# Two-layer gated convolution trunk with modulation, Strassen-style matmuls and layer norms

A Trainium2 kernel in Tile, and a series of changes to it. Each change is traced through the code, then its result is given.

The kernel runs two mixer layers over 2048 rows: a modulated input projection, a causal convolution (31 taps in layer one, 3 in layer two), gating, an output projection and a layer norm. Input projections use seven-product block multiplication, and each projection operand is split into a high and a low `F32R` part; TensorE keeps program order, VectorE and ScalarE evacuate and, with GpSimd, split and convolve. A software clock interleaves the streams: each `tick` runs some convolution steps, advances the given generators once, and then runs the deferred jobs that are due. Tiles share slots by tag, notably 56 of `u`, 5 of `w` and two PSUM banks of `tp`, which the statistics, norm and column transposes all use. `load` issues every DMA behind the last one of chain `w`, and the flag `held[0]` keeps `statistics` off the `tp` banks while `a_norm` holds both.

## The inputs

The reference program's inputs, by name, type and shape:

~~~text
x: float32 [1, 2048, 1024]
c: float32 [1, 1024]
ada_w: float32 [2, 1024, 3072]
ada_b: float32 [2, 3072]
a_w_in: float32 [1, 1024, 3072]
a_b_in: float32 [1, 3072]
a_conv_w: float32 [1, 31, 1024]
a_conv_b: float32 [1, 1024]
a_ln_g: float32 [1, 1024]
a_ln_b: float32 [1, 1024]
a_w_out: float32 [1, 1024, 1024]
a_b_out: float32 [1, 1024]
b_w_in: float32 [1, 1024, 4096]
b_conv_w: float32 [1, 3, 1024]
b_w_out: float32 [1, 1024, 1024]
post_ln_g: float32 [2, 1024]
post_ln_b: float32 [2, 1024]
~~~

## The kernel

This version passes the check below.

~~~python
from collections import deque
from contextlib import ExitStack
import concourse.bass as bass
import concourse.tile as tile
from concourse import mybir
from concourse.masks import make_identity
from concourse._compat import with_exitstack
F32 = mybir.dt.float32
F32R = mybir.dt.float32r
AF = mybir.ActivationFunctionType
ALU = mybir.AluOpType
PSUM = bass.MemoryType.PSUM
DRAM = bass.MemoryType.DRAM
P = 128
D = 1024
S = 2048
K = D // P
KH = K // 2
T = 512
NT = T // P
NQ = S // T
KA = 31
KB = 3
HA = KA // 2
DEPTH = 2
ALPHA = (2.0 * DEPTH) ** 0.25
EPS = 1e-5
BOOST = 100000
BUFS = dict(u=56, raw=4, s=1, w=5, ta=8, hin=1, xk=2, xs=1, pt=1, acc=3, tv=2, uf=6)
BANKS = dict(mm=4, tp=2, conv=2)
RATE = dict(a=3.2, b=3.4, o=1)
LAG = 8
LEAD = 3
@with_exitstack
def hybrid_trunk(ctx, tc, x, c, ada_w, ada_b, a_w_in, a_b_in, a_conv_w, a_conv_b,
                 a_ln_g, a_ln_b, a_w_out, a_b_out, b_w_in, b_conv_w, b_w_out,
                 post_ln_g, post_ln_b, out):
    nc = tc.nc
    pool = lambda name, bufs=1, **kw: ctx.enter_context(tc.tile_pool(name=name, bufs=bufs, **kw))
    const = pool("const")
    dram = pool("dram", space=DRAM)
    sb = pool("sb")
    psum = pool("psum", space=PSUM)
    def st(tag, shape, name, dtype=F32):
        return sb.tile(shape, dtype, tag=tag, bufs=BUFS[tag], name=name)
    def bank(tag, name):
        return psum.tile([P, T], F32, tag=tag, bufs=BANKS[tag], name=name)
    chains = {}
    def load(dst, src, chain="w"):
        with ExitStack() as order:
            for key in {"w", chain}:
                if key in chains:
                    order.enter_context(tc.issue_after(chains[key]))
            chains[chain] = nc.sync.dma_start(dst, src).ins
    def store(dst, src):
        nc.sync.dma_start(dst, src)
    late = []
    def store_late(dst, src, then=None):
        late.append((dst, src, then))
    def flush(after=None):
        with ExitStack() as order:
            if after is not None:
                order.enter_context(tc.issue_after(after.ins))
            for dst, src, _ in late:
                nc.scalar.dma_start(dst, src)
        for *_, then in late:
            if then is not None:
                then()
        late.clear()
    urgent = lambda: tc.high_priority(offset=BOOST)
    def matmul(*args, **kw):
        return tc.keep_in_program_order(nc.tensor.matmul(*args, **kw))
    def transpose(*args):
        return tc.keep_in_program_order(nc.tensor.transpose(*args))
    clock = [0]
    waiting = []
    def defer(ticks, job):
        waiting.append((clock[0] + ticks, job))
    due_taps = [0.0]
    def tick(taps, *gens):
        clock[0] += 1
        due_taps[0] += taps
        conv_steps(int(due_taps[0]))
        due_taps[0] -= int(due_taps[0])
        for gen in gens:
            next(gen, None)
        due = [job for at, job in waiting if at <= clock[0]]
        waiting[:] = [w for w in waiting if w[0] > clock[0]]
        for job in due:
            job()
    ident = const.tile([P, P], F32, name="ident")
    make_identity(nc, ident)
    ones = const.tile([P, P], F32, name="ones")
    nc.vector.memset(ones, 1.0)
    mhalf = const.tile([P, 1], F32, name="mhalf")
    nc.gpsimd.memset(mhalf, -0.5)
    half_col = const.tile([P, 1], F32, name="half_col")
    nc.vector.memset(half_col, 0.5)
    col = {}
    cols = lambda v: v.rearrange("(j p) -> j p", p=P)
    first = [("c", cols(c[0]), K),
             ("ada_b0", cols(ada_b[0]), 3 * K)]
    second = [("ada_b1", cols(ada_b[1]), 3 * K),
              ("b_in", cols(a_b_in[0]), 3 * K),
              ("conv_b", cols(a_conv_b[0]), K),
              ("ln_g", cols(a_ln_g[0]), K),
              ("ln_b", cols(a_ln_b[0]), K),
              ("wb", b_conv_w[0].rearrange("k (j p) -> (k j) p", p=P), KB * K)]
    wa = a_conv_w[0].rearrange("k (j p) -> (k j) p", p=P)
    half = KA * K // 2
    def place_columns(ct, g):
        o = 0
        for key, ap, m in g:
            col[key] = ct[:, o:o + m]
            o += m
    rows_in = {}
    def load_rows(gi, g):
        rt = st("acc", [P, P], f"rt{gi}")
        o = 0
        for key, ap, m in g:
            load(rt[o:o + m, :], ap)
            o += m
        return rt
    def load_columns(gi, g, ct=None):
        n = sum(r[2] for r in g)
        rt = rows_in.pop(gi) if gi in rows_in else load_rows(gi, g)
        pt = bank("conv", f"ptc{gi}")
        transpose(pt[:, :n], rt[:n, :], ident[:n, :n])
        if ct is None:
            ct = const.tile([P, n], F32, name=f"cols{gi}")
        nc.vector.tensor_copy(ct, pt[:, :n])
        place_columns(ct, g)
    second_columns = const.tile([P, sum(r[2] for r in second)], F32, name="second_columns")
    place_columns(second_columns, second)
    load_columns(0, first)
    cond = const.tile([P, K], F32, name="cond")
    nc.scalar.activation(cond, col["c"], AF.Silu)
    w1 = const.tile([P, KA, K], F32, name="w1")
    w2 = const.tile([P, HA + 1, K], F32, name="w2")
    taps_1 = [("wa0", wa[:half], half)]
    taps_2 = [("wa1", wa[half:], KA * K - half)]
    def tap_tables():
        flat = w1.rearrange("p k e -> p (k e)")
        load_columns(2, taps_1, flat[:, :half])
        load_columns(3, taps_2, flat[:, half:])
        nc.vector.tensor_copy(w2[:, 0], w1[:, 0])
        nc.vector.tensor_tensor(w2[:, 1:], w1[:, 2::2], w1[:, 1::2], op=ALU.add)
    dt_ = lambda shape, name: dram.tile(shape, F32, name=name)
    h_dram = [dt_([P, 2, HA + S // 2], f"h_dram{e}") for e in range(K)]
    z_dram = dt_([NQ, K, P, T], "z_dram")
    acc_dram = dt_([NQ, K, P, T], "acc_dram")
    cc_dram = dt_([NQ, K, P, T], "cc_dram")
    x1_dram = dt_([NQ, NT, P, D], "x1_dram")
    gb_dram = dt_([2, P, T], "gb_dram")
    w_dram = [dt_([2, K, P, 2, T], f"w_dram{l}") for l in range(2)]
    zero = const.tile([P, HA], F32, name="zero")
    nc.gpsimd.memset(zero, 0.0)
    def zero_windows():
        for e in range(K):
            for hf in range(2):
                store(h_dram[e][:, hf, :HA], zero)
    quarters = lambda ap: ap.rearrange("(s m two) d -> s two m d", s=2, two=2)
    def rows_of(ap, q, t):
        return quarters(ap)[q // 2, q % 2][t * P:(t + 1) * P]
    def split(src, hi, lo, eng=None):
        nc.scalar.copy(hi, src)
        (eng or nc.gpsimd).tensor_tensor(lo, src, hi.bitcast(F32), op=ALU.subtract)
    def u_tile(src, name, eng=None):
        hi = st("u", [P, T], name + "h", F32R)
        lo = st("u", [P, T], name + "l", F32R)
        split(src, hi, lo, eng)
        return hi, lo
    UN = ("b11", "b21", "t1", "t2", "b22", "t3", "t4")
    def u_columns(xk, hf, k, su, bu, name):
        pt = bank("tp", f"ptx{name}{hf}_{k}")
        for t in range(NT):
            transpose(pt[:, t * P:(t + 1) * P], xk[:, t], ident)
        f = st("uf", [P, T], f"uf{name}{hf}_{k}")
        with urgent():
            nc.scalar.activation(f, pt, AF.Identity, scale=su(k), bias=bu(k))
        return f
    def u_block(src, sc, hf, k, su, bu, name, tag):
        xk = st(tag, [P, NT, P], f"xk{name}{hf}_{k}")
        load(xk, quarters(src)[sc, hf][:, k * P:(k + 1) * P]
             .rearrange("(t p) j -> p t j", p=P), "u")
        return u_columns(xk, hf, k, su, bu, name)
    def u_first(U, fs, name):
        with urgent():
            U["b11"].append(u_tile(fs[0], name + "b11"))
            U["b21"].append(u_tile(fs[1], name + "b21"))
    def u_second(U, f0, f1, name):
        (b11, b21), (b12, b22) = f0, f1
        tt = lambda o, a, b: nc.vector.tensor_tensor(o, a, b, op=ALU.subtract)
        with urgent():
            tt(b11, b12, b11)
            U["t1"].append(u_tile(b11, name + "t1", nc.vector))
            U["b22"].append(u_tile(b22, name + "b22"))
            tt(b11, b22, b11)
            U["t2"].append(u_tile(b11, name + "t2"))
            tt(b12, b22, b12)
            U["t3"].append(u_tile(b12, name + "t3"))
            t4 = st("uf", [P, T], f"{name}t4")
            tt(t4, b21, b11)
            U["t4"].append(u_tile(t4, name + "t4", nc.vector))
    def u_stages(U, f0s, f1s, name):
        tt = lambda o, a, b: nc.vector.tensor_tensor(o, a, b, op=ALU.subtract)
        pairs = [(*f0, *f1) for f0, f1 in zip(f0s, f1s)]
        eng = lambda i: nc.vector if i % 2 else nc.gpsimd
        t4s = []
        def add(key, i, src):
            U[key].append(u_tile(src, f"{name}{i}{key}", eng(i)))
        with urgent():
            for i, (b11, b21, b12, b22) in enumerate(pairs):
                tt(b11, b12, b11)
                add("t1", i, b11)
            for i, (b11, b21, b12, b22) in enumerate(pairs):
                tt(b11, b22, b11)
                add("t2", i, b11)
            for i, (b11, b21, b12, b22) in enumerate(pairs):
                tt(b12, b22, b12)
                t4s.append(st("uf", [P, T], f"{name}t4_{i}"))
                tt(t4s[i], b21, b11)
            for i, (b11, b21, b12, b22) in enumerate(pairs):
                add("b22", i, b22)
            for i, (b11, b21, b12, b22) in enumerate(pairs):
                add("t3", i, b12)
            for i, (b11, b21, b12, b22) in enumerate(pairs):
                add("t4", i, t4s[i])
    kept = {}
    PARTS = (1, 2, 5, 6, 3, 7, 4)
    class Pair:
        def __init__(self, w, key, c0, c1, sc, U, before, after):
            self.w, self.key, self.c0, self.c1, self.sc = w, key, c0, c1, sc
            self.U, self.before, self.after = U, before, after
            self.name = f"{key[0]}{key[1]}_{sc}"
            self.parts, self.t, self.banks = {}, {}, {}
            self.gen = None
            self.adds = (nc.gpsimd, nc.gpsimd)
            self.tags = dict(x="mm", y="mm", z="mm")
        def part(self, p):
            if self.gen is None:
                self.gen = self.make()
            while p not in self.parts:
                next(self.gen)
            return self.parts[p]
        def make(self):
            if self.key in kept:
                for n, p in enumerate(PARTS):
                    wt = st("w", [P, 2, KH, P], f"w{self.name}_{p}", F32R)
                    load(wt.bitcast(F32), kept[self.key][n])
                    self.parts[p] = wt
                    yield
                return
            keep = kept[self.key] = dt_([7, P, 2, KH, P], f"kept{self.name}")
            def blocks(j, c):
                raw = st("raw", [P, K, P], f"raw{self.name}_{j}")
                load(raw, self.w[:, c:c + P].rearrange("(k p) j -> p k j", p=P))
                raw = raw.rearrange("p (i b) j -> p b i j", b=2)
                return raw[:, 0], raw[:, 1]
            a11, a12 = blocks(0, self.c0)
            tt, tt2 = (eng.tensor_tensor for eng in self.adds)
            for n, p in enumerate(PARTS):
                if p == 5:
                    a21, a22 = blocks(1, self.c1)
                    s = st("s", [P, KH, P], f"s{self.name}")
                src = s if p in (5, 6, 3) else None
                if p == 1:
                    src = a11
                elif p == 2:
                    src = a12
                elif p == 5:
                    tt(s, a21, a22, op=ALU.add)
                elif p == 6:
                    tt(s, s, a11, op=ALU.subtract)
                elif p == 3:
                    tt2(s, a12, s, op=ALU.subtract)
                elif p == 7:
                    tt2(a11, a11, a21, op=ALU.subtract)
                    src = a11
                else:
                    src = a22
                wt = st("w", [P, 2, KH, P], f"w{self.name}_{p}", F32R)
                split(src, wt[:, 0], wt[:, 1])
                store_late(keep[n], wt.bitcast(F32))
                self.parts[p] = wt
                yield
        BANK = {1: "x", 6: "x", 7: "x", 4: "x", 2: "y", 5: "z", 3: "z"}
        BLOCK = {1: "b11", 2: "b21", 3: "b22", 4: "t4", 5: "t1", 6: "t2", 7: "t3"}
        def mm(self, p, i):
            b = self.BANK[p]
            if b not in self.banks:
                self.banks[b] = bank(self.tags[b], f"p{b}{self.name}")
            ps, wt = self.banks[b], self.part(p)
            uh, ul = self.U[self.BLOCK[p]][i]
            first = p in (1, 2, 5)
            start, stop = first and i == 0, i == KH - 1
            matmul(ps, wt[:, 0, i], uh, start=start, stop=False,
                             skip_group_check=not first)
            matmul(ps, wt[:, 0, i], ul, start=False, stop=False,
                             skip_group_check=not first)
            matmul(ps, wt[:, 1, i], uh, start=False, stop=stop,
                             skip_group_check=not first)
        def evacuate(self, p):
            t, bk = self.t, self.banks
            scale, bias0, bias1 = self.before
            def snap(key, b, scale, bias):
                t[key] = st("ta", [P, T], f"{key}{self.name}")
                if bias is None:
                    done = nc.scalar.copy(t[key], bk[b])
                else:
                    done = nc.scalar.activation(t[key], bk[b], AF.Identity, scale=scale, bias=bias)
                flush(done)
            def add(key, b, scale):
                if scale == 1.0:
                    nc.vector.tensor_tensor(t[key], bk[b], t[key], op=ALU.add)
                else:
                    nc.vector.scalar_tensor_tensor(out=t[key], in0=bk[b], scalar=scale, in1=t[key],
                                                   op0=ALU.mult, op1=ALU.add)
            with urgent():
                if p == 1:
                    snap("c11", "x", scale, bias0)
                elif p == 6:
                    snap("c12", "x", scale, bias0)
                elif p == 5:
                    snap("c22", "z", 1.0, bias1)
                elif p == 2:
                    add("c11", "y", scale)
                    self.after(self, "c11")
                elif p == 3:
                    add("c12", "z", scale)
                    self.after(self, "c12")
                elif p == 7:
                    add("c22", "x", 1.0)
                    self.after(self, "c22")
                else:
                    self.after(self, "c21")
    def product(pair, p, ks=range(KH)):
        for i in ks:
            pair.mm(p, i)
            if i == KH - 1:
                pair.evacuate(p)
    def order_of(n, first=0):
        seq = []
        for p in range(first, n - 3):
            seq += [(p, 3), (p + 1, 1), (p, 7), (p + 1, 2), (p + 1, 5), (p, 4), (p + 1, 6)]
        c, a, b = n - 3, n - 2, n - 1
        return seq + [(c, 3), (a, 1), (c, 7), (b, 1), (c, 4)] + [
            (a, 2), (b, 2), (a, 5), (a, 6), (a, 3), (b, 5), (b, 6), (b, 3),
            (a, 7), (b, 7), (a, 4), (b, 4)]
    mod0 = const.tile([P, KH, 2, 2], F32, name="mod0")
    su0 = lambda k: mod0[:, k // 2, 1, k % 2:k % 2 + 1]
    bu0 = lambda k: mod0[:, k // 2, 0, k % 2:k % 2 + 1]
    ab0 = const.tile([P, 2, K], F32, name="ab0")
    nc.vector.tensor_copy(ab0[:, 0], col["ada_b0"][:, :K])
    nc.vector.tensor_scalar(ab0[:, 1], col["ada_b0"][:, K:2 * K], 1.0, None, op0=ALU.add)
    def modulation_a(i):
        pm = bank("conv", f"pm{i}")
        raws = []
        for j in range(K):
            raw = st("u", [P, 2, 2 * P], f"adak{i}_{j}")
            load(raw, ada_w[0, j * P:(j + 1) * P, :2 * D].rearrange("p (m d) -> p m d", m=2)
                 [:, :, 2 * i * P:(2 * i + 2) * P])
            raws.append(raw)
        acc = raws[0]
        with urgent():
            nc.vector.tensor_scalar(acc, acc, cond[:, :1], None, op0=ALU.mult)
            for j in range(1, 4):
                nc.vector.scalar_tensor_tensor(out=acc, in0=raws[j], scalar=cond[:, j:j + 1],
                                               in1=acc, op0=ALU.mult, op1=ALU.add)
        for m in range(2):
            for b in range(2):
                o = m * 2 + b
                for j in range(4, K):
                    matmul(pm[:, o:o + 1], raws[j][:, m, b * P:(b + 1) * P],
                           cond[:, j:j + 1], start=(j == 4), stop=False)
                matmul(pm[:, o:o + 1], acc[:, m, b * P:(b + 1) * P], ones[:, :1],
                       start=False, stop=True)
        with urgent():
            for m in range(2):
                nc.vector.tensor_tensor(mod0[:, i, m], pm[:, 2 * m:2 * m + 2],
                                        ab0[:, m, 2 * i:2 * i + 2], op=ALU.add)
    sh1 = const.tile([P, K], F32, name="sh1")
    sc1 = const.tile([P, K], F32, name="sc1")
    def ada_sum(l, m, h, res):
        o = m * D + h * T
        acc = res[l, m, h] = st("uf", [P, T], f"ada{l}_{m}_{h}")
        for kk in range(0, K, 2):
            raw = st("raw", [P, 2, T], f"adaw{l}_{m}_{h}_{kk}")
            load(raw, ada_w[l, kk * P:(kk + 2) * P, o:o + T].rearrange("(j p) n -> p j n", p=P),
                 "back")
            for j in range(2):
                nc.scalar.activation(raw[:, j], raw[:, j], AF.Identity,
                                     scale=cond[:, kk + j:kk + j + 1])
            if kk == 0:
                nc.gpsimd.tensor_tensor(acc, raw[:, 0], raw[:, 1], op=ALU.add)
            else:
                for j in range(2):
                    nc.gpsimd.tensor_tensor(acc, acc, raw[:, j], op=ALU.add)
            yield
    def modulation_b(m, h, acc):
        mod = (sh1, sc1)[m]
        pm = bank("tp", f"pmb{m}_{h}")
        for j in range(4):
            matmul(pm[:, j:j + 1], acc[:, j * P:(j + 1) * P], ones[:, :1], start=True, stop=True)
        o = m * K + h * 4
        nc.vector.scalar_tensor_tensor(out=mod[:, h * 4:(h + 1) * 4], in0=pm[:, :4],
                                       scalar=float(m), in1=col["ada_b1"][:, o:o + 4],
                                       op0=ALU.add, op1=ALU.add)
    def fold_gate(l, h, w_out, acc, bias=None):
        sl = slice(h * T, (h + 1) * T)
        grow = st("uf", [P, T], f"grow{l}_{h}")
        load(grow, ada_b[l:l + 1, 2 * D + h * T:2 * D + (h + 1) * T].broadcast_to([P, T]), "back")
        pg = bank("tp", f"pg{l}_{h}")
        matmul(pg, ones, acc, start=True, stop=True)
        nc.vector.tensor_tensor(grow, pg, grow, op=ALU.add)
        nc.gpsimd.tensor_scalar(grow, grow, 1.0 / ALPHA, None, op0=ALU.mult)
        if bias is not None:
            row = st("uf", [P, T], f"gb{l}_{h}")
            load(row, bias[0:1, sl].broadcast_to([P, T]), "back")
            nc.gpsimd.tensor_tensor(row, row, grow, op=ALU.mult)
            store_late(gb_dram[h], row)
        for k in range(K):
            w = st("raw", [P, 2, T], f"wf{l}_{h}_{k}")
            load(w[:, 1], w_out[k * P:(k + 1) * P, sl], "back")
            nc.gpsimd.tensor_tensor(w[:, 1], w[:, 1], grow, op=ALU.mult)
            wr = w.bitcast(F32R)
            split(w[:, 1], wr[:, 0], wr[:, 1])
            store_late(w_dram[l][h, k], w)
            yield
    todo = deque()
    ready = {}
    stats = {}
    carry = const.tile([P, K], F32, name="carry")
    nc.gpsimd.memset(carry, 0.0)
    negb = const.tile([P, K], F32, name="negb")
    def conv_a(e, sc):
        R = HA + 1
        tiles = {}
        even = lambda r: tiles["h"][:, 0, r:r + T]
        odd = lambda r: tiles["h"][:, 1, r + 1:r + 1 + T]
        both = lambda r: tiles["xs"][:, r:r + T]
        name = f"{sc}_{e}"
        def mac(out, src, w, acc, op=ALU.add):
            nc.vector.scalar_tensor_tensor(out=tiles[out], in0=src, scalar=w, in1=tiles[acc],
                                           op0=ALU.mult, op1=op)
        def begin():
            h = tiles["h"] = st("hin", [P, 2, HA + T], f"h{name}")
            nc.sync.dma_start(h, h_dram[e][:, :, sc * T:sc * T + HA + T])
            a = tiles["a"] = bank("conv", f"pca{name}")
            b = tiles["b"] = bank("conv", f"pcb{name}")
            nc.scalar.activation(b, odd(0), AF.Identity, scale=w1[:, 1, e:e + 1])
            lead = tiles["lead"] = st("tv", [P, T], f"lead{name}")
            nc.scalar.activation(lead, even(0), AF.Identity, scale=w1[:, 0, e:e + 1])
            for r in range(1, LEAD):
                part = st("tv", [P, T], f"part{name}_{r}")
                nc.scalar.activation(part, even(r), AF.Identity, scale=w1[:, 2 * r, e:e + 1])
                nc.gpsimd.tensor_tensor(lead, lead, part, op=ALU.add)
            xs = tiles["xs"] = st("xs", [P, HA + T], f"xs{name}")
            nc.gpsimd.tensor_tensor(xs, h[:, 0], h[:, 1], op=ALU.add)
        def tap_e(r):
            mac("a", even(r), w1[:, 2 * r, e:e + 1], "lead" if r == LEAD else "a")
        def tap_o(r):
            mac("b", odd(r), w1[:, 2 * r + 1, e:e + 1], "b")
        def turn():
            pt = tiles["t"] = st("pt", [P, 1 + T], f"pt{name}")
            nc.gpsimd.tensor_copy(pt[:, :1], carry[:, e:e + 1])
            nc.scalar.copy(pt[:, 1:], tiles["b"])
            nc.gpsimd.tensor_copy(carry[:, e:e + 1], pt[:, T:])
        def out_even():
            y = tiles["y0"] = st("acc", [P, T], f"acc0{name}")
            nc.vector.scalar_tensor_tensor(out=y, in0=tiles["a"],
                                           scalar=col["conv_b"][:, e:e + 1],
                                           in1=tiles["t"][:, :T], op0=ALU.add, op1=ALU.add)
            given(y, 2 * sc)
        def both_less():
            nc.vector.scalar_tensor_tensor(out=tiles["a"], in0=tiles["a"],
                                           scalar=negb[:, e:e + 1], in1=tiles["t"][:, 1:],
                                           op0=ALU.add, op1=ALU.add)
            b = tiles["b"] = bank("conv", f"pcd{name}")
            nc.scalar.activation(b, both(R // 2), AF.Identity, scale=w2[:, R // 2, e:e + 1])
        def tap_s(r):
            if r < R // 2:
                mac("a", both(r), w2[:, r, e:e + 1], "a", ALU.subtract if r == 0 else ALU.add)
            else:
                mac("b", both(r), w2[:, r, e:e + 1], "b")
        def out_odd():
            y = st("acc", [P, T], f"acc1{name}")
            nc.scalar.copy(y, tiles["b"])
            nc.vector.tensor_tensor(y, tiles["a"], y, op=ALU.add)
            given(y, 2 * sc + 1)
        def given(y, q):
            store(acc_dram[q, e], y)
            defer(LAG, lambda: statistics(e, q, y))
        todo.append(begin)
        evens, odds = deque(range(LEAD, R)), deque(range(1, R - 1))
        order = [odds.popleft(), odds.popleft()]
        todo.extend(lambda r=r: tap_o(r) for r in order)
        while evens or odds:
            if evens:
                todo.append(lambda r=evens.popleft(): tap_e(r))
            if odds:
                todo.append(lambda r=odds.popleft(): tap_o(r))
        todo.insert(len(todo) - 1, turn)
        todo.append(out_even)
        todo.append(both_less)
        for r in range(R // 2):
            todo.append(lambda r=r: tap_s(r))
            if r:
                todo.append(lambda r=r: tap_s(R // 2 + r))
        todo.append(out_odd)
    emitted = [0] * NQ
    held = [False]
    def release():
        held[0] = False
    def statistics(e, q, acc):
        if held[0]:
            defer(1, lambda: statistics(e, q, acc))
            return
        emitted[q] += 1
        if q not in stats:
            stats[q] = const.tile([P, NT, K, 6], F32, tag="s6", bufs=3, name=f"s6{q}")
        pt = bank("tp", f"pl{q}_{e}")
        for t in range(NT):
            transpose(pt[:, t * P:(t + 1) * P], acc[:, t * P:(t + 1) * P], ident)
        with urgent():
            for t in range(NT):
                nc.vector.bn_stats(stats[q][:, t, e, :], pt[:, t * P:(t + 1) * P])
    def conv_steps(n):
        for _ in range(min(n, len(todo))):
            todo.popleft()()
    w_in_a, w_in_b = a_w_in[0], b_w_in[0]
    half_b = const.tile([P, 2, K], F32, name="half_b")
    windows = set()
    def after_ag(e, sc):
        def window(pair, key, hf):
            store_late(h_dram[e][:, hf, HA + sc * T:HA + (sc + 1) * T], pair.t[key],
                       lambda: windows.add((e, sc, hf)))
        def after(pair, key):
            t = pair.t
            hb = half_b[:, 1, e:e + 1]
            if key == "c22":
                flush(nc.scalar.activation(t["c22"], t["c22"], AF.Tanh, scale=0.5, bias=hb))
                nc.vector.scalar_tensor_tensor(out=t["c22"], in0=t["c22"], scalar=1.0, in1=t["c12"],
                                               op0=ALU.add, op1=ALU.mult)
                window(pair, "c22", 1)
            elif key == "c21":
                t["c21"] = st("ta", [P, T], f"c21{pair.name}")
                flush(nc.scalar.activation(t["c21"], pair.banks["x"], AF.Tanh, scale=0.5, bias=hb))
                nc.vector.scalar_tensor_tensor(out=t["c21"], in0=t["c21"], scalar=1.0, in1=t["c11"],
                                               op0=ALU.add, op1=ALU.mult)
                window(pair, "c21", 0)
        return after
    def after_zz(e, sc):
        def after(pair, key):
            t = pair.t
            hf = int(key in ("c12", "c22"))
            if key == "c21":
                t["c21"] = st("ta", [P, T], f"c21{pair.name}")
                flush(nc.scalar.activation(t["c21"], pair.banks["x"], AF.Silu,
                                           bias=col["b_in"][:, 2 * K + e + 1:2 * K + e + 2]))
            else:
                flush(nc.scalar.activation(t[key], t[key], AF.Silu))
            store_late(z_dram[sc * 2 + hf, e + int(key in ("c21", "c22"))], t[key])
        return after
    def pairs_a(sc, U):
        bias = lambda m, e: col["b_in"][:, m * K + e:m * K + e + 1]
        res = []
        for e in range(K):
            res.append(Pair(w_in_a, ("a", e), e * P, D + e * P, sc, U,
                            (0.5, half_b[:, 0, e:e + 1], None), after_ag(e, sc)))
            if e % 2:
                f = e - 1
                res.append(Pair(w_in_a, ("z", f), 2 * D + f * P, 2 * D + e * P, sc, U,
                                (1.0, bias(2, f), bias(2, e)), after_zz(f, sc)))
        return res
    def a_norm(q, gs):
        assert emitted[q] == K
        flush()
        held[0] = True
        mv = const.tile([P, 2, NT], F32, tag="mvn", bufs=2, name=f"mv{q}")
        sb_ = const.tile([P, 2, NT], F32, tag="sbn", bufs=2, name=f"sb{q}")
        with urgent():
            for t in range(NT):
                nc.vector.bn_aggr(mv[:, :, t], stats[q][:, t])
            nc.gpsimd.tensor_scalar(sb_[:, 1], mv[:, 1], EPS, None, op0=ALU.add)
            nc.gpsimd.tensor_tensor(sb_[:, 0], sb_[:, 1], mhalf.broadcast_to([P, NT]), op=ALU.pow)
            nc.vector.scalar_tensor_tensor(out=sb_[:, 1], in0=mv[:, 0], scalar=-1.0, in1=sb_[:, 0],
                                           op0=ALU.mult, op1=ALU.mult)
        rows = []
        for i in range(2):
            pt = bank("tp", f"pb{q}_{i}")
            with urgent():
                for t in range(NT):
                    transpose(pt[:, t * P:(t + 1) * P],
                                        sb_[:, i, t:t + 1].broadcast_to([P, P]), ident)
            rows.append(pt)
        yield
        for e in range(K):
            v = st("uf", [P, T], f"v{q}_{e}")
            load(v, acc_dram[q, e], "n")
            zz = st("uf", [P, T], f"zz{q}_{e}")
            load(zz, z_dram[q, e], "n")
            with urgent():
                nc.vector.tensor_tensor(v, rows[0], v, op=ALU.mult)
                nc.vector.tensor_tensor(v, rows[1], v, op=ALU.add)
                nc.scalar.activation(v, v, AF.Silu, scale=col["ln_g"][:, e:e + 1],
                                     bias=col["ln_b"][:, e:e + 1])
                nc.vector.tensor_tensor(v, v, zz, op=ALU.mult)
                gs.append(u_tile(v, f"ga{q}_{e}"))
            yield
        defer(5, release)
    def b_gate(q, gs):
        for e in range(K):
            v = st("uf", [P, T], f"vb{q}_{e}")
            load(v, cc_dram[q, e], "n")
            with urgent():
                gs.append(u_tile(v, f"gb{q}_{e}", nc.vector if e % 2 else nc.gpsimd))
    def row_tiles(name, src):
        ts = []
        for h in range(2):
            r = st("u", [P, T], f"{name}_{h}")
            load(r, src(h), "r")
            ts.append(r)
        return ts
    def out_rows(q, l):
        wide = lambda ap: (lambda h: ap[:, h * T:(h + 1) * T].broadcast_to([P, T]))
        rows = [row_tiles(f"g{l}_{q}", wide(post_ln_g[l:l + 1, :])),
                row_tiles(f"b{l}_{q}", wide(post_ln_b[l:l + 1, :]))]
        if l == 0:
            rows.append(row_tiles(f"gb{q}", lambda h: gb_dram[h]))
        return rows
    def mixer_out(q, l, gs, rows, fs=None):
        g, b, *gb = rows
        mid = lambda t: x1_dram[q, t]
        ends = [(lambda t, ap=ap: rows_of(ap, q, t)) for ap in (x, out)]
        src, dst = ((ends[0], mid), (mid, ends[1]))[l]
        rts, s6s, late_ = {}, [], deque()
        def residual(t, h):
            rt = rts[t, h] = st("ta", [P, T], f"r{l}_{q}_{t}_{h}")
            load(rt, src(t)[:, h * T:(h + 1) * T], "r")
            if l == 0:
                with urgent():
                    nc.gpsimd.tensor_tensor(rt, rt, gb[0][h], op=ALU.add)
            if h == 0:
                s6s.append(const.tile([P, 2, 6], F32, tag="s6o", bufs=5, name=f"s6{l}_{q}_{t}"))
        def finish(t, rs, mv):
            eng = nc.gpsimd if l == 0 else nc.vector
            nb = const.tile([P, 1], F32, tag="nb", bufs=6, name=f"nb{l}_{q}_{t}")
            nc.vector.scalar_tensor_tensor(out=nb, in0=mv[:, 0:1], scalar=-1.0, in1=rs,
                                           op0=ALU.mult, op1=ALU.mult)
            for h in range(2):
                r = rts[t, h]
                eng = nc.gpsimd if (t + h) % 2 else nc.vector
                nc.scalar.activation(r, r, AF.Identity, scale=rs, bias=nb)
                eng.tensor_tensor(r, r, g[h], op=ALU.mult)
                eng.tensor_tensor(r, r, b[h], op=ALU.add)
                store(dst(t)[:, h * T:(h + 1) * T], r)
            if l == 0:
                defer(6 if q % 2 else 9, lambda: columns(t))
        def columns(t):
            for h in range(2):
                pt = bank("tp", f"ptx{q}_{t}_{h}")
                for j in range(4):
                    transpose(pt[:, j * P:(j + 1) * P], rts[t, h][:, j * P:(j + 1) * P], ident)
                with urgent():
                    for j in range(4):
                        k = h * 4 + j
                        nc.scalar.activation(fs[k][:, t * P:(t + 1) * P],
                                             pt[:, j * P:(j + 1) * P], AF.Identity,
                                             scale=sc1[:, k:k + 1], bias=sh1[:, k:k + 1])
        def evacuate(t, h):
            r = rts[t, h]
            with urgent():
                nc.vector.tensor_tensor(r, pss[t], r, op=ALU.add)
                nc.vector.bn_stats(s6s[t][:, h, :], r)
                if h == 1:
                    mv = const.tile([P, 2], F32, tag="mv", bufs=6, name=f"mv{l}_{q}_{t}")
                    nc.vector.bn_aggr(mv, s6s[t])
                    rs = const.tile([P, 1], F32, tag="rs", bufs=6, name=f"rs{l}_{q}_{t}")
                    nc.gpsimd.tensor_scalar(rs, mv[:, 1:2], EPS / ALPHA ** 2, None, op0=ALU.add)
                    nc.gpsimd.tensor_tensor(rs, rs, mhalf, op=ALU.pow)
                    finish(t, rs, mv)
        for t in range(NT):
            residual(t, 0)
        yield
        for h in range(2):
            pss = [bank("mm", f"po{l}_{q}_{h}_{t}") for t in range(NT)]
            ws = {}
            ks = [[k] for k in range(K)]
            if h == 1 and (l == 0 or q == NQ - 1):
                ks[4:] = [[4, 5, 6, 7]]
            for group in ks:
                for k in group:
                    ws[k] = st("w", [P, 2, T], f"wr{l}_{q}_{h}_{k}", F32R)
                    load(ws[k].bitcast(F32), w_dram[l][h, k])
                for t in range(NT):
                    for k in group:
                        sl = slice(t * P, (t + 1) * P)
                        (gh, gl), wt = gs[k], ws[k]
                        matmul(pss[t], gh[:, sl], wt[:, 0], start=(k == 0), stop=False)
                        matmul(pss[t], gh[:, sl], wt[:, 1], start=False, stop=False)
                        matmul(pss[t], gl[:, sl], wt[:, 0], start=False, stop=(k == K - 1))
                    if group[-1] == K - 1:
                        evacuate(t, h)
                    if len(group) > 1:
                        yield
                if h == 0 and group[0] >= 4:
                    residual(group[0] - 4, 1)
                if len(group) == 1:
                    yield
    halo_b = const.tile([P, 2, K], F32, name="halo_b")
    nc.gpsimd.memset(halo_b, 0.0)
    cc_tiles, gates = {}, {}
    def after_cv(e, sc):
        wbc = lambda k: col["wb"][:, k * K + e:k * K + e + 1]
        def conv(pair, hbs):
            for hf in range(2):
                nc.gpsimd.tensor_copy(hbs[hf][:, :1], halo_b[:, hf, e:e + 1])
                nc.gpsimd.tensor_copy(halo_b[:, hf, e:e + 1], hbs[hf][:, T:T + 1])
            for hf in range(2):
                views = [hbs[hf][:, 1:1 + T], hbs[1 - hf][:, hf:hf + T], hbs[hf][:, :T]]
                cc = cc_tiles[e, sc, hf] = st("ta", [P, T + 1], f"cc{pair.name}_{hf}")[:, :T]
                nc.scalar.activation(cc, views[0], AF.Identity, scale=wbc(2))
                for k in (1, 0):
                    nc.vector.scalar_tensor_tensor(out=cc, in0=views[2 - k], scalar=wbc(k),
                                                   in1=cc, op0=ALU.mult, op1=ALU.add)
            for job in gates.pop((e, sc), ()):
                job()
        def after(pair, key):
            t = pair.t
            if key == "c22":
                hb = t["hb1"] = st("ta", [P, T + 1], f"hb1{pair.name}")
                nc.gpsimd.tensor_tensor(hb[:, 1:], t["c12"], t["c22"], op=ALU.mult)
            elif key == "c21":
                hb = st("ta", [P, T + 1], f"hb0{pair.name}")
                nc.vector.tensor_tensor(hb[:, 1:], pair.banks["x"], t["c11"], op=ALU.mult)
                conv(pair, (hb, t["hb1"]))
        return after
    def after_zb(e, sc):
        def after(pair, key):
            t = pair.t
            seen = t.setdefault("seen", set())
            seen.add(key)
            def once_there(job):
                if (e, sc, 1) in cc_tiles:
                    job()
                else:
                    gates.setdefault((e, sc), []).append(job)
            def gate(hf, src, eng):
                def job():
                    cc = cc_tiles[e, sc, hf]
                    eng.tensor_tensor(cc, src, cc, op=ALU.mult)
                once_there(job)
            def done(hf):
                once_there(lambda: store_late(cc_dram[sc * 2 + hf, e], cc_tiles[e, sc, hf]))
            if key in ("c11", "c12"):
                flush(nc.scalar.activation(t[key], t[key], AF.Silu))
            if key == "c12":
                gate(0, t["c11"], nc.gpsimd)
                gate(1, t["c12"], nc.gpsimd)
            if key == "c22":
                gate(1, t["c22"], nc.gpsimd)
            if key == "c21":
                gate(0, pair.banks["x"], nc.vector)
                done(0)
            if key in ("c12", "c22") and {"c12", "c22"} <= seen:
                done(1)
        return after
    def pairs_b(sc, U):
        res = []
        for e in range(K):
            res.append(Pair(w_in_b, ("c", e), D + e * P, 2 * D + e * P, sc, U,
                            (1.0, None, None), after_cv(e, sc)))
            res.append(Pair(w_in_b, ("b", e), 3 * D + e * P, e * P, sc, U,
                            (1.0, None, None), after_zb(e, sc)))
        return res
    US = {(l, sc): {n: [] for n in UN} for l in range(2) for sc in range(2)}
    col1 = lambda t: (lambda k: t[:, k:k + 1])
    gs = {(l, q): [] for l in range(2) for q in range(NQ)}
    wanted = deque((e, sc) for sc in range(2) for e in range(K))
    def queue_convs():
        while wanted and all(wanted[0] + (hf,) in windows for hf in range(2)):
            conv_a(*wanted.popleft())
    def u_parts(U, f0, f1, name):
        u_first(U, f0, name)
        u_second(U, f0, f1, name)
    pa = [pairs_a(sc, US[0, sc]) for sc in range(2)]
    n_a = len(pa[0])
    early = ((0, 1), (0, 2), (0, 5), (1, 1))
    def first_products(pairs, ks):
        for k in ks:
            for p, r in early:
                product(pairs[p], r, [k])
    for i in range(KH + 1):
        if i < KH:
            if i == 2:
                rows_in[1] = load_rows(1, second)
            if i == 3:
                rows_in[2] = load_rows(2, taps_1)
                rows_in[3] = load_rows(3, taps_2)
            modulation_a(i)
            fs = [[u_block(x, 0, hf, 2 * i + b, su0, bu0, "ua0", "ta") for b in range(2)]
                  for hf in range(2)]
            u_parts(US[0, 0], *fs, f"ua0{i}")
        if i == 0:
            for p in (1, 2, 5):
                pa[0][0].part(p)
        if i == 3:
            load_columns(1, second, second_columns)
            nc.vector.tensor_scalar(half_b[:, 0], col["b_in"][:, :K], 0.5, None, op0=ALU.mult)
            nc.vector.tensor_scalar(half_b[:, 1], col["b_in"][:, K:2 * K], 0.5, None,
                                    op0=ALU.mult)
            nc.vector.tensor_scalar(negb, col["conv_b"], -1.0, None, op0=ALU.mult)
        if i == 4:
            tap_tables()
            zero_windows()
        if i:
            first_products(pa[0], [i - 1])
    def slowly(gen):
        for _ in gen:
            yield
            yield
    def background(res):
        w = a_w_out[0]
        yield from slowly(ada_sum(0, 2, 0, res))
        yield from slowly(ada_sum(0, 2, 1, res))
        yield from slowly(ada_sum(1, 0, 0, res))
        yield from fold_gate(0, 0, w, res[0, 2, 0], a_b_out)
        yield from slowly(ada_sum(1, 0, 1, res))
        modulation_b(0, 0, res[1, 0, 0])
        yield from fold_gate(0, 1, w, res[0, 2, 1], a_b_out)
        modulation_b(0, 1, res[1, 0, 1])
        yield from slowly(ada_sum(1, 1, 0, res))
        yield from slowly(ada_sum(1, 1, 1, res))
        for n in range(5):
            yield
        modulation_b(1, 0, res[1, 1, 0])
        modulation_b(1, 1, res[1, 1, 1])
    def background_b():
        res = {}
        for h in range(2):
            for _ in ada_sum(1, 2, h, res):
                yield
                yield
        for h in range(2):
            for _ in fold_gate(1, h, b_w_out[0], res[1, 2, h]):
                yield
                yield
                yield
    def second_u():
        for i in range(KH):
            f0, f1 = [], []
            for b in range(2):
                for hf, fs in ((0, f0), (1, f1)):
                    fs.append(u_block(x, 1, hf, 2 * i + b, su0, bu0, "ua1", "xk"))
                    if hf == 0 or b == 0:
                        yield
            u_parts(US[0, 1], f0, f1, f"ua1{i}")
            yield
    back = background({})
    late_a, late_b = n_a - 2, n_a - 1
    moves = {(late_b, 2): 2, (late_a, 5): 2, (late_a, 6): 1, (late_a, 3): 1, (late_b, 5): 1,
             (late_b, 6): 1, (late_b, 3): 2, (late_a, 7): 1, (late_b, 7): 1, (late_a, 4): 2,
             (late_b, 4): 2}
    head = [(0, 6)]
    order_a = [at for at in head + order_of(n_a) if at not in early]
    coming = second_u()
    for p, r in order_a:
        product(pa[0][p], r)
        for n in range(moves.get((p, r), 0)):
            next(coming)
        if (p, r) in ((late_b, 3), (late_a, 4)):
            k = 0 if r == 3 else 1
            product(pa[1][0], 1, [k])
            product(pa[1][0], 2, [k])
        queue_convs()
        tick(1 if (p, r) in moves else RATE["a"])
    flush()
    product(pa[1][0], 5, [0, 1])
    product(pa[1][1], 1, [0, 1])
    first_products(pa[1], [2, 3])
    norms = {q: a_norm(q, gs[0, q]) for q in range(NQ)}
    fu = {}
    outs = {}
    def begin_out(q, l, rows):
        if l == 0:
            fu[q] = [st("u", [P, T], f"ub{q}_{k}") for k in range(K)]
        outs[l, q] = mixer_out(q, l, gs[l, q], rows, fu.get(q))
        next(outs[l, q])
    def wait(n, gen):
        for _ in range(n):
            yield
        yield from gen
    def run_out(l, q, *beside):
        for _ in outs[l, q]:
            tick(RATE["o"], *beside)
        for gen in beside:
            for _ in gen:
                pass
    def join_first(sc):
        for i in range(KH):
            u_first(US[1, sc], fu[2 * sc][2 * i:2 * i + 2], f"ub{sc}{i}")
            yield
    def join(sc):
        halves = [[fu[2 * sc + h][2 * i:2 * i + 2] for i in range(KH)] for h in range(2)]
        u_stages(US[1, sc], *halves, f"ub{sc}")
    def need(q):
        while emitted[q] < K:
            tick(4)
    def ending(pairs, order, rate, q, *beside):
        a, b = len(pairs) - 2, len(pairs) - 1
        gens = list(beside)
        for p, r in order:
            if (p, r) == (b, 5):
                rows = out_rows(q, 0)
            if (p, r) == (a, 6):
                need(q)
                gens.append(norms[q])
            product(pairs[p], r)
            queue_convs()
            tick(rate, *gens)
        for gen in gens:
            for _ in gen:
                pass
        flush()
        begin_out(q, 0, rows)
        return rows
    rows = ending(pa[1], order_a, RATE["a"], 0, back)
    need(1)
    run_out(0, 0, wait(6, norms[1]))
    begin_out(1, 0, rows)
    run_out(0, 1, wait(10, join_first(0)))
    start = [(0, 1), (0, 2), (1, 1), (1, 2), (2, 1), (2, 2), (0, 5), (0, 6), (0, 3), (0, 7),
             (1, 5), (0, 4), (1, 6)]
    pb = [pairs_b(sc, US[1, sc]) for sc in range(2)]
    n_b = len(pb[0])
    order_b = start + [at for at in order_of(n_b, 1) if at not in start]
    for sc in range(2):
        pb[sc][2].tags["y"] = "tp"
    def with_join(sc, order):
        for n, at in enumerate(order):
            if n == 6:
                join(sc)
            yield at
    for pair in pb[0]:
        pair.adds = (nc.vector, nc.gpsimd)
    rows = ending(pb[0], with_join(0, order_b), RATE["b"], 2)
    need(3)
    run_out(0, 2, wait(6, norms[3]))
    begin_out(3, 0, rows)
    run_out(0, 3, wait(10, join_first(1)))
    back = background_b()
    for n, (p, r) in enumerate(with_join(1, order_b)):
        if (p, r) == (n_b - 1, 5):
            rows = out_rows(0, 1)
        if (p, r) == (n_b - 1, 6):
            for _ in back:
                pass
            b_gate(0, gs[1, 0])
        product(pb[1][p], r)
        tick(0, *([back] if n > 8 else ()))
    flush()
    for q in range(NQ):
        begin_out(q, 1, rows)
        if q:
            b_gate(q, gs[1, q])
        run_out(1, q)
_INS = ["x", "c", "ada_w", "ada_b", "a_w_in", "a_b_in", "a_conv_w", "a_conv_b", "a_ln_g", "a_ln_b",
        "a_w_out", "a_b_out", "b_w_in", "b_conv_w", "b_w_out", "post_ln_g", "post_ln_b"]
def kernel(**inputs):
    import numpy as _np
    import concourse.bacc as _bacc
    import concourse.tile as _tile
    from concourse import mybir as _mybir
    from concourse.bass_utils import run_bass_kernel_spmd as _run
    nc = _bacc.Bacc("TRN2", target_bir_lowering=False, num_devices=1)
    arrays, args = {}, []
    for name in _INS:
        a = _np.ascontiguousarray(inputs[name])
        if name == "x":
            a = a.reshape(S, D)
        arrays[f"in_{name}_dram"] = a
        args.append(nc.dram_tensor(f"in_{name}_dram", a.shape, _mybir.dt.from_np(a.dtype),
                                   kind="ExternalInput").ap())
    args.append(nc.dram_tensor("out_0_dram", (S, D), F32, kind="ExternalOutput").ap())
    with _tile.TileContext(nc, schedule_with_timeline_sim=True) as tc:
        hybrid_trunk(tc, *args)
    r = _run(nc, [arrays], core_ids=[0])
    return r.results[0]["out_0_dram"].reshape(1, S, D)
~~~

## The check

Each version is built for the chip and then run in the instruction-level simulator with its race detector on. The run must end, and the outputs must be finite and agree with the reference within bounds. A version can fail by a data race (a PSUM bank conflict among them), a semaphore race, a deadlock, NaN or inf, wrong values, a read of memory that it has not written, or a refusal by the build. The simulator fills memory that was never written with NaN and refuses most reads of bytes that still belong to an earlier tile. Tile gives a tile its slot at its first write; tiles of one tag take their slots in the order in which the code first writes them, while other ready work may be reordered; a deadlock over slots is found when the kernel is built.

## Change 1, to the kernel above

~~~diff
--- before.py
+++ after.py
@@ -608,7 +608,9 @@
                 nc.vector.tensor_tensor(v, v, zz, op=ALU.mult)
                 gs.append(u_tile(v, f"ga{q}_{e}"))
             yield
-        defer(5, release)
+        for n in range(6):
+            yield
+        held[0] = False
     def b_gate(q, gs):
         for e in range(K):
             v = st("uf", [P, T], f"vb{q}_{e}")
@@ -656,7 +658,7 @@
                 eng.tensor_tensor(r, r, b[h], op=ALU.add)
                 store(dst(t)[:, h * T:(h + 1) * T], r)
             if l == 0:
-                defer(6 if q % 2 else 9, lambda: columns(t))
+                defer(5 if q % 2 else 9, lambda: columns(t))
         def columns(t):
             for h in range(2):
                 pt = bank("tp", f"ptx{q}_{t}_{h}")
@@ -927,7 +929,7 @@
         return rows
     rows = ending(pa[1], order_a, RATE["a"], 0, back)
     need(1)
-    run_out(0, 0, wait(6, norms[1]))
+    run_out(0, 0, wait(3, norms[1]))
     begin_out(1, 0, rows)
     run_out(0, 1, wait(10, join_first(0)))
     start = [(0, 1), (0, 2), (1, 1), (1, 2), (2, 1), (2, 2), (0, 5), (0, 6), (0, 3), (0, 7),
@@ -939,14 +941,14 @@
         pb[sc][2].tags["y"] = "tp"
     def with_join(sc, order):
         for n, at in enumerate(order):
-            if n == 6:
+            if n == 5:
                 join(sc)
             yield at
     for pair in pb[0]:
         pair.adds = (nc.vector, nc.gpsimd)
     rows = ending(pb[0], with_join(0, order_b), RATE["b"], 2)
     need(3)
-    run_out(0, 2, wait(6, norms[3]))
+    run_out(0, 2, wait(3, norms[3]))
     begin_out(3, 0, rows)
     run_out(0, 3, wait(10, join_first(1)))
     back = background_b()
~~~

The change clears `held[0]` inside `a_norm` after six extra yields instead of by a deferred `release`, starts `norms[1]` and `norms[3]` after three ticks, and moves odd-quarter `columns` and `join` one tick earlier. Two things are to be checked: whether no `statistics` or `columns` transposes claim a `tp` bank before `a_norm` finishes reading `rows`, and whether every `columns(t)` has written `fu` before `join` reads it.

In `ending`, `norms[0]` is called in the nine ticks from product `(a, 6)`; the drain `for _ in gen:` then runs its six extra yields without a tick and clears `held[0]`. `wait(3, norms[1])` puts the `rows` transposes in tick 4 of `run_out(0, 0)` and block `e` in tick 5 + e, so the last read of `rows` is coded in tick 12 of 16. `held[0]` stays True until the drain after tick 16, and each due `statistics` job defers itself. Even `columns(t)` are deferred in steps 13 to 16 by nine, to ticks 21 to 24. No such `tp` claim falls between; `need(3)` leaves `norms[3]` no `statistics` job at all.

Those `columns` therefore run in ticks 5 to 8 of the next `run_out`, and `join_first` starts there in tick 11. Odd ones are due at 12 + t + 5, which is ticks 1 to 4 of the following product loop. `if n == 5:` calls `join` after five ticks, with both `fu` lists full, and before `(0, 5)`, the first product to use `t1`.

Verdict: it passes the check.

Result: the version passed the check.

## Change 2, to the kernel above

~~~diff
--- before.py
+++ after.py
@@ -927,7 +927,7 @@
         return rows
     rows = ending(pa[1], order_a, RATE["a"], 0, back)
     need(1)
-    run_out(0, 0, wait(6, norms[1]))
+    run_out(0, 0, wait(3, norms[1]))
     begin_out(1, 0, rows)
     run_out(0, 1, wait(10, join_first(0)))
     start = [(0, 1), (0, 2), (1, 1), (1, 2), (2, 1), (2, 2), (0, 5), (0, 6), (0, 3), (0, 7),
~~~

The change starts `norms[1]` after three ticks of `run_out(0, 0)` instead of six. Two things are to be checked: whether the `release` deferred by `norms[0]` has run before `norms[1]` sets `held[0]`, and whether the `u` and `uf` tiles of `norms[1]` can get slots at the earlier position while `mixer_out` still reads `gs[0, 0]`.

The drain in `ending` runs `defer(5, release)` for `norms[0]` after its 80th tick. The eight first-half convolutions take 376 steps and end by tick 52, so `emitted[1]` is 8 and `need(1)` does not tick. `release` is due in tick 5 of `run_out(0, 0)`, yet `norms[1]` sets `held[0] = True` in tick 4. `release` then clears the new hold, and the parked second-half `statistics` jobs, the first of them parked since tick 74 of `ending`, run in tick 5.

Slots of `u` suffice: 16 for `gs[0, 0]`, 6 for `rows`, 16 new, of 56; each split frees its `uf` pair.

The two `tp` banks decide. `norms[1]` holds both until block 7 is read, and the `pl{q}_{e}` transposes wait for one. TensorE keeps program order, so the matmuls from `k` = 5 stand behind them. Weights 5, 6, 7 and, for `h` = 1, 0 and 1 fill the five `w` slots; the load of weight 2 waits. In tick 11 `load(v, acc_dram[q, e], "n")` for `e` = 6 is queued behind that load. Its reads of the banks never come, and the circle closes.

Verdict: it deadlocks.

Result: the version deadlocked.

~~~text
DeadlockException: Deadlock detected!
Tile pt1_3_6773 (needed by I-6774, InstTensorCopy from kernel.py::466) is waiting for a slot of tag 'pt' of pool 'sb' (bufs=1); all of that tag's slots are held by pt1_2_6182.
Tile h1_4_6930 (needed by I-6931, InstDMACopy from kernel.py::448) is waiting for a slot of tag 'hin' of pool 'sb' (bufs=1); all of that tag's slots are held by h1_3_6470.
Tile acc01_2_6253 (needed by I-6254, InstTensorScalarPtr from kernel.py::471) is waiting for a slot of tag 'acc' of pool 'sb' (bufs=3); all of that tag's slots are held by acc01_1_5116, acc11_0_4810, acc11_1_5324.
Tile xs1_3_6483 (needed by I-6484, InstTensorTensor from kernel.py::459) is waiting for a slot of tag 'xs' of pool 'sb' (bufs=1); all of that tag's slots are held by xs1_2_5355.
[cut]
~~~

## Change 3, to the kernel above

~~~diff
--- before.py
+++ after.py
@@ -205,10 +205,9 @@
     def u_stages(U, f0s, f1s, name):
         tt = lambda o, a, b: nc.vector.tensor_tensor(o, a, b, op=ALU.subtract)
         pairs = [(*f0, *f1) for f0, f1 in zip(f0s, f1s)]
-        eng = lambda i: nc.vector if i % 2 else nc.gpsimd
         t4s = []
         def add(key, i, src):
-            U[key].append(u_tile(src, f"{name}{i}{key}", eng(i)))
+            U[key].append(u_tile(src, f"{name}{i}{key}", nc.vector))
         with urgent():
             for i, (b11, b21, b12, b22) in enumerate(pairs):
                 tt(b11, b12, b11)
@@ -356,8 +355,9 @@
     def modulation_a(i):
         pm = bank("conv", f"pm{i}")
         raws = []
+        last = st("raw", [P, 2, 2, 2 * P], f"adal{i}")
         for j in range(K):
-            raw = st("u", [P, 2, 2 * P], f"adak{i}_{j}")
+            raw = last[:, j - 6] if j > 5 else st("u", [P, 2, 2 * P], f"adak{i}_{j}")
             load(raw, ada_w[0, j * P:(j + 1) * P, :2 * D].rearrange("p (m d) -> p m d", m=2)
                  [:, :, 2 * i * P:(2 * i + 2) * P])
             raws.append(raw)
~~~

The change puts every low-part subtraction in `u_stages` on `nc.vector` and places the last two weight blocks of each `modulation_a` in a `raw` tile instead of `u` tiles. Two things are to be checked: whether the four `raw` slots cover `last` beside the blocks the early `Pair` objects retain, and whether each split in `u_stages` reads `b11` and `b12` before their in-place overwrite.

`raw` has four slots, and `last` is 2 × 2 × 256 = 1024 elements per partition, the size of a `[P, K, P]` block. The early products need parts 1, 2 and 5 of pair 0, which load two blocks, and part 1 of pair 1, which loads one. Those three stay, because parts 7 and 4 come later. Each `last` is read only by the `modulation_a` matmuls for `j` = 6 and 7, which depend on loads issued before the next `last`. First writes run: `last` 0, two blocks, `last` 1, one block in the slot of `last` 0, then `last` 2 and `last` 3 each in the slot of the one before. Three retained plus one make four.

In `u_stages`, `add("t1", i, b11)` emits the ScalarE copy and the VectorE subtraction of `b11` before the next loop emits `tt(b11, b22, b11)`. `t4` is taken from `b11` with no later overwrite, and `b12` is split after its only one. Tile tracks these write-after-read pairs whichever engine does the subtraction, so every split sees its own difference.

Verdict: it passes the check.

Result: the version passed the check.

## Change 4, to the kernel above

~~~diff
--- before.py
+++ after.py
@@ -918,7 +918,7 @@
                 gens.append(norms[q])
             product(pairs[p], r)
             queue_convs()
-            tick(rate, *gens)
+            tick(1 if norms[q] in gens else rate, *gens)
         for gen in gens:
             for _ in gen:
                 pass
@@ -929,7 +929,7 @@
     need(1)
     run_out(0, 0, wait(6, norms[1]))
     begin_out(1, 0, rows)
-    run_out(0, 1, wait(10, join_first(0)))
+    run_out(0, 1, wait(9, join_first(0)))
     start = [(0, 1), (0, 2), (1, 1), (1, 2), (2, 1), (2, 2), (0, 5), (0, 6), (0, 3), (0, 7),
              (1, 5), (0, 4), (1, 6)]
     pb = [pairs_b(sc, US[1, sc]) for sc in range(2)]
@@ -948,7 +948,7 @@
     need(3)
     run_out(0, 2, wait(6, norms[3]))
     begin_out(3, 0, rows)
-    run_out(0, 3, wait(10, join_first(1)))
+    run_out(0, 3, wait(9, join_first(1)))
     back = background_b()
     for n, (p, r) in enumerate(with_join(1, order_b)):
         if (p, r) == (n_b - 1, 5):
~~~

The change lowers the convolution rate in `ending` to one step per tick while `norms[q]` is listed, and starts each `join_first` one tick earlier. Two things are to be checked: whether all four `columns(t)` have filled the even-quarter `fu` tiles before `u_first` reads them, and whether `need` can still bring `emitted` to `K` for the odd quarters before their `a_norm` starts.

An even quarter's `finish(t, rs, mv)` runs in step 13 + t of its `run_out`, after 12 + t ticks, and defers `columns(t)` by nine. The run has 16 ticks, so the four jobs fall in ticks 5 to 8 of the next `run_out`. `wait(9, join_first(0))` spends nine calls and reaches `u_first` in tick 10, two ticks after the last `columns`; the second half has the same spacing. All 512 columns of each `fu` tile it reads are written.

One convolution is 47 steps. The eight of the first half, 376 steps, end by tick 52 of the second layer-one pass, and their `statistics` by tick 60; the lower rate starts with `(a, 6)` in tick 72. So `need(1)` finds `emitted[1]` at 8. By the end of the two following `run_out` calls about 480 of all 752 steps are done. At 3.4 a tick the rest takes some 80 ticks and eight more for `statistics`, while `(a, 6)` is tick 104 of 112. `emitted[3]` is then 8 too, and both odd `a_norm` assertions hold.

Verdict: it passes the check.

Result: the version passed the check.

## Change 5, to the kernel above

~~~diff
--- before.py
+++ after.py
@@ -927,9 +927,9 @@
         return rows
     rows = ending(pa[1], order_a, RATE["a"], 0, back)
     need(1)
-    run_out(0, 0, wait(6, norms[1]))
+    run_out(0, 0, wait(3, norms[1]))
     begin_out(1, 0, rows)
-    run_out(0, 1, wait(10, join_first(0)))
+    run_out(0, 1, wait(7, join_first(0)))
     start = [(0, 1), (0, 2), (1, 1), (1, 2), (2, 1), (2, 2), (0, 5), (0, 6), (0, 3), (0, 7),
              (1, 5), (0, 4), (1, 6)]
     pb = [pairs_b(sc, US[1, sc]) for sc in range(2)]
~~~

The change starts `norms[1]` after three ticks of `run_out(0, 0)` instead of six, and `join_first(0)` after seven ticks of `run_out(0, 1)` instead of ten. Two things are to be checked: whether the `release` deferred by `norms[0]` runs before `norms[1]` sets `held[0]`, and whether all four `columns(t)` have written `fu[0]` before the first `u_first` reads it.

`ending` makes 80 ticks and its drain then runs `defer(5, release)`. `emitted[1]` reached 8 by tick 60, so `need(1)` adds none. `norms[1]` sets `held[0] = True` in tick 4 of `run_out(0, 0)`, and the old `release` clears it in tick 5. Parked `statistics` jobs then code their `pl{q}_{e}` transposes, with only block 0 of `norms[1]` emitted.

Both `tp` banks are its `rows`, so those transposes wait until block 7 is read. Matmuls keep program order and wait behind them from `k` = 5. Weights 5, 6, 7, and 0, 1 of `h` = 1, occupy all five `w` slots; weight 2 cannot load. `load` queues the `v` tile of block 6, coded in tick 11, behind that transfer. Block 6 never reads `rows`, no bank is freed, and the build deadlocks.

`columns(3)` of quarter 0 is due in tick 8 of `run_out(0, 1)`. `wait(7, join_first(0))` reaches `u_first` in tick 8, and `tick` advances generators before due jobs, so the last 128 columns of the first two `fu[0]` tiles would be read unwritten. That second fault is one for the simulator; the slot deadlock stops the build first.

Verdict: it deadlocks.

Result: the version deadlocked.

~~~text
DeadlockException: Deadlock detected!
Tile pt1_3_6773 (needed by I-6774, InstTensorCopy from kernel.py::466) is waiting for a slot of tag 'pt' of pool 'sb' (bufs=1); all of that tag's slots are held by pt1_2_6190.
Tile h1_4_6930 (needed by I-6931, InstDMACopy from kernel.py::448) is waiting for a slot of tag 'hin' of pool 'sb' (bufs=1); all of that tag's slots are held by h1_3_6470.
Tile acc01_2_6253 (needed by I-6254, InstTensorScalarPtr from kernel.py::471) is waiting for a slot of tag 'acc' of pool 'sb' (bufs=3); all of that tag's slots are held by acc01_1_5116, acc11_0_4810, acc11_1_5324.
Tile xs1_3_6483 (needed by I-6484, InstTensorTensor from kernel.py::459) is waiting for a slot of tag 'xs' of pool 'sb' (bufs=1); all of that tag's slots are held by xs1_2_5355.
[cut]
~~~
